# A change to a kernel

A Trainium2 kernel in Tile. Each change is traced through the code before it is run; then its result is given, and at the end why.

## The inputs

From the reference program:

~~~python
D_MODEL = 2048
BATCH = 1
SEQ = 256
DEPTH = 1
EPS = 1e-6
A_HEADS = 16
A_KV_HEADS = 4
A_HEAD_DIM = 64
A_WIDTH = A_HEADS * A_HEAD_DIM
A_KV_WIDTH = A_KV_HEADS * A_HEAD_DIM
WINDOW = 128
BLOCK = 128
ROT_DIM = A_HEAD_DIM // 4
ROPE_THETA = 500000.0
B_HEADS = 8
B_KEY_DIM = 128
B_VAL_DIM = 128
B_KEY_WIDTH = B_HEADS * B_KEY_DIM
B_WIDTH = B_HEADS * B_VAL_DIM
CHUNK = 64
FF_DIM = 5632
PLE_DIM = 256
SPLITS = (A_WIDTH, A_KV_WIDTH, A_KV_WIDTH, B_KEY_WIDTH, B_KEY_WIDTH, B_WIDTH, B_WIDTH, D_MODEL, D_MODEL)
IN_DIM = A_WIDTH + 2 * A_KV_WIDTH + 2 * B_KEY_WIDTH + 2 * B_WIDTH + 2 * D_MODEL
kernel_name = "hybrid_swa_sink_hgrn2_macaron_ple"
_drawn_inputs = setup_inputs
def setup_inputs(seed: int = 0) -> dict:
    key = jax.random.key(seed)
    ks = jax.random.split(key, 24)
    def nrm(k, shape, fan_in):
        return jax.random.normal(k, shape, jnp.float32) * fan_in ** -0.5
    def gain(k, shape):
        return 1.0 + 0.02 * jax.random.normal(k, shape, jnp.float32)
    return {
        "x": jax.random.normal(ks[0], (BATCH, SEQ, D_MODEL), jnp.float32),
        "p": jax.random.normal(ks[1], (DEPTH, BATCH, SEQ, PLE_DIM), jnp.float32),
        "positions": jnp.broadcast_to(jnp.arange(SEQ, dtype=jnp.int32), (BATCH, SEQ)),
        "ffn1_norm": gain(ks[2], (DEPTH, D_MODEL)),
        "ffn1_w_gate": nrm(ks[3], (DEPTH, D_MODEL, FF_DIM), D_MODEL),
        "ffn1_w_up": nrm(ks[4], (DEPTH, D_MODEL, FF_DIM), D_MODEL),
        "ffn1_w_down": nrm(ks[5], (DEPTH, FF_DIM, D_MODEL), FF_DIM),
        "mix_norm": gain(ks[6], (DEPTH, D_MODEL)),
        "w_in": nrm(ks[7], (DEPTH, D_MODEL, IN_DIM), D_MODEL),
        "attn_sinks": 0.5 * jax.random.normal(ks[8], (DEPTH, A_HEADS), jnp.float32),
        "hgrn_lower_bound": 0.1 * jax.random.normal(ks[9], (DEPTH + 1, B_KEY_WIDTH), jnp.float32),
        "hgrn_norm": gain(ks[10], (DEPTH, B_WIDTH)),
        "w_up_a": nrm(ks[11], (DEPTH, A_WIDTH, D_MODEL), A_WIDTH),
        "w_up_b": nrm(ks[12], (DEPTH, B_WIDTH, D_MODEL), B_WIDTH),
        "w_out": nrm(ks[13], (DEPTH, D_MODEL, D_MODEL), D_MODEL),
        "ffn2_norm": gain(ks[14], (DEPTH, D_MODEL)),
        "ffn2_w_gate": nrm(ks[15], (DEPTH, D_MODEL, FF_DIM), D_MODEL),
        "ffn2_w_up": nrm(ks[16], (DEPTH, D_MODEL, FF_DIM), D_MODEL),
        "ffn2_w_down": nrm(ks[17], (DEPTH, FF_DIM, D_MODEL), FF_DIM),
        "ple_norm": gain(ks[18], (DEPTH, D_MODEL)),
        "ple_w_gate": nrm(ks[19], (DEPTH, D_MODEL, D_MODEL), D_MODEL),
        "ple_w_proj": nrm(ks[20], (DEPTH, PLE_DIM, D_MODEL), PLE_DIM),
        "final_norm": gain(ks[21], (D_MODEL,)),
    }
def setup_inputs(seed=0):
    import zlib
    import numpy as np
    out = dict(_drawn_inputs(seed))
    spreads = {}
    factors = {'ffn1_norm': 6.663,
     'mix_norm': 6.206,
     'attn_sinks': 200.0,
     'hgrn_lower_bound': 8.0,
     'hgrn_norm': 24.31,
     'ffn2_norm': 25.191,
     'ple_norm': 200.0,
     'final_norm': 21.088,
     'p': 3.05,
     'ple_w_gate': 13.026,
     'ple_w_proj': 3.04}
    for name, (base, spread) in spreads.items():
        noise = np.random.default_rng([zlib.crc32(name.encode()), seed]).standard_normal(out[name].shape)
        drawn = base * np.exp(spread * noise) if base else spread * noise
        out[name] = __import__('jax').numpy.asarray(drawn.astype(out[name].dtype))
    for name, factor in factors.items():
        out[name] = (out[name] * factor).astype(out[name].dtype)
    return out
~~~

## The kernel

This version passes the check below. Parts that the changes do not touch are left out, as marked.

~~~python
import math
from contextlib import ExitStack
import numpy as np
import concourse.bass as bass
import concourse.tile as tile
from concourse import mybir
from concourse._compat import with_exitstack
F32 = mybir.dt.float32
F32R = mybir.dt.float32r
I32 = mybir.dt.int32
U8 = mybir.dt.uint8
AF = mybir.ActivationFunctionType
ALU = mybir.AluOpType
AX = mybir.AxisListType
P = 128
D = 2048
S = 256
KC = D // P
FF = 5632
EPS = 1e-6
LEVELS = (1, 2, 4, 8, 16, 32, 64)
AHEAD = 4
LEAD = 3
ACTS = 23
PRIO = 3000
class Operands:
    def __init__(self):
        self.plain, self.roles = {}, {}
    def plain_at(self, k):
        return self.plain[k // 4][k // 2 % 2][:, k % 2]
class Weights:
    def __init__(self, tc, pool, order, aps):
        self.tc, self.nc, self.pool = tc, tc.nc, pool
        self.order, self.aps = order, aps
        self.done = 0
        self.loaded = 0
        self.raws = {}
        self.used = 0
        self.ready = {}
        self.delayed = []
        self.queues = [[], []]
    def later(self, n, fn):
        self.delayed.append([n, fn])
    def pump(self):
        for d in self.delayed:
            d[0] -= 1
        due = [d for d in self.delayed if d[0] <= 0]
        self.delayed = [d for d in self.delayed if d[0] > 0]
        for _, fn in due:
            fn()
        for q, width in zip(self.queues, (1, 2)):
# ... lines 52 to 56 left out
    def drain(self):
        while self.delayed or any(self.queues):
            self.pump()
    def tile(self, tag, i, bufs, dt=F32R):
        return self.pool.tile([P, 1024], dt, tag=tag, name=f"{tag}{i}", bufs=bufs)
    def load(self, parts=1):
# ... lines 63 to 65 left out
        if key[0] == "S":
            _, first, second, q, role = key
            if role > 3:
                return
            (name, nb), kg = ((first, 2 * q), (first, 2 * q + 1), (second, 2 * q + 1), (second, 2 * q))[role]
            idx = (kg, nb)
        else:
            name, idx = key
        src = self.aps[name]
        for j in idx:
            src = src[j]
        with self.tc.high_priority(offset=PRIO if i > 12 else 0):
            raw = self.raws[i] = self.tile("raw", i, 8, F32)
            n = 1024 // parts
            for p in range(parts):
                c = slice(p * n, (p + 1) * n)
                self.nc.sync.dma_start(raw[:, c], src[:, c])
    def prep(self, parts=1):
        nc = self.nc
        i = self.done
        self.done += 1
        while self.loaded < min(i + 1 + (LEAD if i > 12 else 0), len(self.order)):
            self.load(parts)
        key = self.order[i]
        add = lambda out, a, b: nc.vector.tensor_tensor(out, a, b, op=ALU.add)
        with self.tc.high_priority(offset=PRIO if i > 12 else 0):
            role = key[-1] if key[0] == "S" else 0
            raws = [self.raws.get(i - role + k) for k in range(4)]
            src = raws[(0, 1, 2, 0, 2, 3, 1)[role]]
            if role == 3:
                b11, b21, b22, b12 = raws
                add(b22, b12, b22)
                add(b12, b11, b12)
                add(b11, b11, b22)
            elif role == 6:
                add(raws[1], raws[1], raws[0])
            hi, lo = self.tile("whi", i, 5), self.tile("wlo", i, 5)
            n = 1024 // parts
            for p in range(parts):
                c = slice(p * n, (p + 1) * n)
                nc.scalar.copy(hi[:, c], src[:, c])
                nc.vector.tensor_tensor(lo[:, c], src[:, c], hi[:, c].bitcast(F32), op=ALU.subtract)
        if key[0] != "S":
            del self.raws[i]
        elif role == 6:
            for k in range(4):
                del self.raws[i - 6 + k]
        self.ready[i] = (hi, lo)
    def next(self, key):
        i = self.used
        assert self.order[i] == key, (self.order[i], key)
        self.used += 1
        while self.done < min(i + 1 + AHEAD, len(self.order)):
            self.prep()
        self.pump()
        return self.ready.pop(i)
FF_SLICES = (((0, 3), (0, 2)), ((3, 5), (2, 4)), ((5, 7), (4, 6)), ((7, 9), (6, 8)), ((9, 11), (8, 11)))
PATTERN = "PSPS"
PAIRS = ("w_i", "w_og", "w_qa")
MIX = (("fq", 0), ("kv", 0), ("fq", 1), ("fq", 2), ("fq", 3))
GATES = ((0, 1), (), (2,), (3,))
LATE = (3, 3, 3, 2)
def weight_order():
    order = []
    def add(name, *idx):
        order.append((name, tuple(idx)))
    def block(name, nb, kg1=8, kg0=0):
        for kg in range(kg0, kg1):
            add(name, kg, nb)
    def ffn(n):
        for (a, b), (da, db) in FF_SLICES:
            for c in range(a, b):
                g, u = f"ffn{n}_gate", f"ffn{n}_up"
                if n == 1 and c == 0:
                    block(g, c)
                    block(u, c)
                    continue
                for q, kind in enumerate(PATTERN):
                    if kind == "S":
                        order.extend(("S", (g, c), (u, c), q, role) for role in range(7))
                    else:
                        order.extend((v, (2 * q + k, c)) for k in range(2) for v in (g, u))
            for nb in range(4):
                block(f"ffn{n}_down", nb, 2 * db, 2 * da)
    def pair(first, second):
        for q, kind in enumerate(PATTERN):
            if kind == "S":
                order.extend(("S", first, second, q, role) for role in range(7))
            else:
                order.extend((name, (2 * q + k, nb)) for k in range(2) for name, nb in (first, second))
    ffn(1)
    for name in PAIRS:
        pair((name, 0), (name, 1))
    for what, j in MIX:
        if what == "fq":
            for h in (2 * j, 2 * j + 1):
                for w in ("w_f", "w_q"):
                    for hh in range(2):
                        add(w, h, hh)
        else:
            block("w_kv", j)
    for nb in range(4):
        for g in GATES[nb]:
            block("w_ga", g)
            block("w_gb", g)
        block("w_ua", nb, 4)
        block("w_ub", nb, 4)
    for nb in (0, 2):
        pair(("w_out", nb), ("w_out", nb + 1))
    ffn(2)
    block("ple_proj", 0, 1)
    block("ple_proj", 1, 1)
    pair(("ple_gate", 0), ("ple_gate", 1))
    for nb in (2, 3):
        block("ple_proj", nb, 1)
        block("ple_gate", nb)
    return order
@with_exitstack
def decoder_layer(ctx: ExitStack, tc: tile.TileContext, io, out):
    nc = tc.nc
    const = ctx.enter_context(tc.tile_pool(name="const", bufs=1))
    sb = ctx.enter_context(tc.tile_pool(name="sb", bufs=1))
    psum = ctx.enter_context(tc.tile_pool(name="psum", bufs=1, space=bass.MemoryType.PSUM))
    def acc(name):
        return psum.tile([P, 512], F32, tag="acc", name=name, bufs=4)
    def misc(shape, name):
        return psum.tile(shape, F32, tag="misc", name=name, bufs=4)
    counter = [0]
    def uid(s):
        counter[0] += 1
        return f"{s}_{counter[0]}"
    def atile(shape=(P, 2, 2, S), dt=F32R, name="act"):
        return sb.tile(list(shape), dt, tag="act", name=uid(name), bufs=ACTS)
    def etile(shape=(P, 512), name="e"):
        return sb.tile(list(shape), F32, tag="e", name=uid(name), bufs=4)
    def gtile(shape=(P, 2, S), name="g"):
        return sb.tile(list(shape), F32, tag="g", name=uid(name), bufs=3)
    ident = const.tile([P, P], F32, name="ident")
    vecs = const.tile([P, 72], F32, name="vecs")
    ones = const.tile([P, P], F32, name="ones")
    nhalf = const.tile([P, 4], F32, name="nhalf")
    nc.gpsimd.memset(nhalf, -0.5)
    nc.gpsimd.memset(ones, 1.0)
    warm = const.tile([P, 4], F32, name="warm")
    nc.scalar.activation(warm, nhalf, AF.Silu)
    nc.scalar.dma_start(vecs, io["vecs"])
    gains = {n: vecs[:, i * KC:(i + 1) * KC] for i, n in enumerate(("ffn1", "mix", "ffn2", "ple"))}
    hgain = vecs[:, 64:72]
    x = [[sb.tile([P, 512], F32, tag=f"x{t}{nb}", name=f"x{t}{nb}") for nb in range(4)] for t in range(2)]
    W = Weights(tc, sb, weight_order(), io)
    def new_hT(stage):
        return [atile(name=f"hT{stage}") for _ in range(8)]
    def split_scaled(dst, src, g, vector=False):
        if vector:
            nc.vector.tensor_scalar(dst[:, 0], src, g, None, op0=ALU.mult)
        else:
            nc.scalar.activation(dst[:, 0], src, AF.Copy, scale=g)
        nc.vector.scalar_tensor_tensor(dst[:, 1], src, g, dst[:, 0].bitcast(F32), op0=ALU.mult, op1=ALU.subtract)
    def square_sum(ss, src):
        junk = etile([P, 512], name="junk")
        nc.scalar.activation(junk[:, 0:src.shape[1]], src, AF.Square, accum_out=ss)
    def inv_rms(ss, stage):
        r = const.tile([P, ss.shape[1]], F32, name=f"rstd{stage}")
        nc.vector.tensor_reduce(r, ss, axis=AX.X, op=ALU.add)
        nc.vector.tensor_scalar(r, r, 1.0 / D, EPS, op0=ALU.mult, op1=ALU.add)
        nc.gpsimd.tensor_tensor(r, r, nhalf[:, 0:ss.shape[1]], op=ALU.pow)
        return r
    def broadcast_cols(r, stage):
        dg = gtile([P, 2, P], name="dg")
        ps = misc([P, S], uid("rb"))
        for t in range(2):
            nc.vector.tensor_scalar(dg[:, t], ident, r[:, t:t + 1], None, op0=ALU.mult)
            nc.tensor.matmul(ps[:, t * P:(t + 1) * P], ones, dg[:, t], start=True, stop=True)
        rB = sb.tile([P, S], F32, tag="rB", name=f"rB{stage}", bufs=1)
        nc.scalar.copy(rB, ps)
        return rB
    def block_a(name, nb, stat, kgs=8, kg0=0, bank=acc):
        ps = [bank(uid("pa")) for _ in range(2)]
        for j in range(kgs):
            parts = [v.rearrange("p (c n) -> p c n", c=2) for v in W.next((name, (kg0 + j, nb)))]
            mm_a(ps, parts, stat, j, (0, 1), j == kgs - 1)
        return ps
    def mm_a(ps, parts, stat, j, ts, last, cols=slice(0, 512)):
        hi, lo = (v[:, :, cols] for v in parts)
        for c in range(2):
            ks = stat(2 * j + c)
            for t in ts:
                tok = slice(t * P, (t + 1) * P)
                nc.tensor.matmul(ps[t], ks[:, 0, tok], hi[:, c], start=(j == 0 and c == 0), stop=False)
                nc.tensor.matmul(ps[t], ks[:, 1, tok], hi[:, c], start=False, stop=False)
        for c in range(2):
            ks = stat(2 * j + c)
            for t in ts:
                tok = slice(t * P, (t + 1) * P)
                nc.tensor.matmul(ps[t], ks[:, 0, tok], lo[:, c], start=False, stop=(last and c == 1))
    def chunk_b(name, f, mov, halves=2):
        ps = acc(uid("pb"))
        for j in range(halves):
            hi, lo = W.next((name, (f, j)))
            hi, lo = (v.rearrange("p (c n) -> p c n", c=8) for v in (hi, lo))
            for c0 in (0, 4):
                k = 8 * j + c0
                mm_b(ps, hi[:, c0:c0 + 4], lo[:, c0:c0 + 4], lambda c: mov(k + c), k == 0, k + 4 == 8 * halves)
        return ps
    def mm_b(ps, hi, lo, mov, first, last):
        for c in range(4 - last):
            nc.tensor.matmul(ps, hi[:, c], mov(c), start=(first and c == 0), stop=False)
        for c in range(4):
            nc.tensor.matmul(ps[:, 0:S], lo[:, c], mov(c)[:, 0], start=False, stop=False)
        if last:
            nc.tensor.matmul(ps, hi[:, 3], mov(3), start=False, stop=True)
    def evac_b(dst, ps, rB=None):
        nc.scalar.copy(dst, ps[:, S:2 * S])
        nc.vector.tensor_tensor(dst, ps[:, 0:S], dst, op=ALU.add)
        if rB is not None:
            nc.vector.tensor_tensor(dst, dst, rB, op=ALU.mult)
    def split(dst, src):
        nc.scalar.copy(dst[:, 0], src)
        nc.vector.tensor_tensor(dst[:, 1], src, dst[:, 0].bitcast(F32), op=ALU.subtract)
    def transpose_split(dst, srcs, kp):
        pt = misc([P, 2, S], uid("tp"))
        for c in range(2):
            for t in range(2):
                i = 2 * kp + c
                nc.tensor.transpose(pt[:, c, t * P:(t + 1) * P], srcs[t][:, i * P:(i + 1) * P], ident)
        with tc.high_priority(offset=PRIO + 1000):
            nc.scalar.copy(dst[:, :, 0], pt)
            nc.vector.tensor_tensor(dst[:, :, 1], pt, dst[:, :, 0].bitcast(F32), op=ALU.subtract)
    def transposed(srcs, kp, name):
        pt = misc([P, 2, S], uid(name))
        for c in range(2):
            for t in range(2):
                i = 2 * kp + c
                nc.tensor.transpose(pt[:, c, t * P:(t + 1) * P], srcs[t][:, i * P:(i + 1) * P], ident)
        return pt
    def scaled_parts(A, q, s, gain, kind):
        xs = [etile(name="xs") for _ in range(2)]
        for t in range(2):
            nc.scalar.activation(xs[t], x[t][q], AF.Copy, scale=s[:, t:t + 1])
        A.plain[q] = [atile(name="ap") for _ in range(2)]
        if kind == "S":
            full = [atile([P, 4, 2, P], F32, name="af") for _ in range(2)]
            quarter = full[0].rearrange("p (k c) t n -> p k c t n", k=2)
        for kp in range(2):
            pt = transposed(xs, kp, "tx")
            for c in range(2):
                f = 4 * q + 2 * kp + c
                if kind == "P":
                    split_scaled(A.plain[q][kp][:, c], pt[:, c], gain[:, f:f + 1])
                else:
                    nc.scalar.activation(quarter[:, kp, c], pt[:, c].rearrange("p (t n) -> p t n", t=2), AF.Copy, scale=gain[:, f:f + 1])
            if kind == "S":
                v = quarter[:, kp].rearrange("p c t n -> p c (t n)")
                dst = A.plain[q][kp]
                nc.scalar.copy(dst[:, :, 0], v)
                nc.vector.tensor_tensor(dst[:, :, 1], v, dst[:, :, 0].bitcast(F32), op=ALU.subtract)
        if kind == "P":
            return
        A.roles[q] = sum_parts(A, q, quarter, full[1])
    def role_parts(A, q):
        full, sums = (atile([P, 4, 2, P], F32, name="af") for _ in range(2))
        quarter = full.rearrange("p (k c) t n -> p k c t n", k=2)
        for kp in range(2):
            v = A.plain[q][kp].bitcast(F32)
            nc.vector.tensor_tensor(quarter[:, kp].rearrange("p c t n -> p c (t n)"), v[:, :, 0], v[:, :, 1], op=ALU.add)
        A.roles[q] = sum_parts(A, q, quarter, sums)
    def sum_parts(A, q, quarter, sums):
        a11, a21, a12, a22 = (quarter[:, k, :, t] for k in range(2) for t in range(2))
        a5, a6, a7, a3 = (sums[:, i] for i in range(4))
        for o, u, v in ((a5, a21, a22), (a6, a11, a5), (a7, a21, a11), (a3, a12, a6)):
            nc.vector.tensor_tensor(o, u, v, op=ALU.subtract)
        hi, lo = (atile([P, 4, 2, P], name="as") for _ in range(2))
        nc.scalar.copy(hi, sums)
        nc.vector.tensor_tensor(lo, sums, hi.bitcast(F32), op=ALU.subtract)
        raw = lambda k, t: lambda c: tuple(A.plain[q][k][:, c, h, t * P:(t + 1) * P] for h in range(2))
        mix = lambda i: lambda c: (hi[:, i, c], lo[:, i, c])
        return (raw(0, 0), raw(1, 0), mix(3), mix(1), mix(2), mix(0), raw(1, 1))
    def strassen_group(first, second, A, pattern, post):
        banks = {}
        done = {}
        P1, P2, Q3, Q6, Q7, Q5, P4, PE_ = range(8)
        def bank(i):
            if i not in banks:
                banks[i] = (acc if i < 4 else misc)(*((uid("ps"),) if i < 4 else ([P, 512], uid("ps"))))
            return banks[i]
        def todo(i):
            return 6 * pattern.count("S") * (i < 7) + 12 * pattern.count("P") * (i in (P2, Q3, P4, PE_))
        def mm(i, stat, mov):
            done[i] = done.get(i, 0) + 1
            nc.tensor.matmul(bank(i), stat, mov, start=done[i] == 1, stop=done[i] == todo(i))
        def tt(out, b, other, op=ALU.add):
            nc.vector.tensor_tensor(out, banks[b], other, op=op)
        def evict():
            while steps and all(done.get(b) == todo(b) for b in steps[0][0]):
                steps.pop(0)[1]()
        g, u, tmp = (atile([P, 2, 512], F32, name="ff") for _ in range(3))
        p1, v2 = tmp[:, 0], tmp[:, 1]
        steps = {
            "p1": ((P1,), lambda: nc.scalar.copy(p1, banks[P1])),
            "g0": ((P1, P2), lambda: (tt(g[:, 0], P2, p1), post(g, 0, 0))),
            "v2": ((P1, Q6), lambda: tt(v2, Q6, p1, ALU.subtract)),
            "v3": ((Q6, Q7), lambda: tt(g[:, 1], Q7, v2)),
            "w": ((Q6, Q5), lambda: tt(u[:, 0], Q5, v2)),
            "v4": ((Q7, Q5), lambda: tt(u[:, 1], Q5, g[:, 1])),
            "g1": ((P4, Q5), lambda: (tt(g[:, 1], P4, g[:, 1], ALU.subtract), post(g, 1, 0))),
            "u0": ((Q3, Q5), lambda: (tt(u[:, 0], Q3, u[:, 0]), post(u, 0, 1))),
            "u1": ((PE_, Q5), lambda: (tt(u[:, 1], PE_, u[:, 1]), post(u, 1, 1))),
        }
        by_end = "p1 g0 v2 v3 w v4 u0 u1 g1" if pattern[-1] == "S" else "p1 v2 v3 w v4 g0 g1 u0 u1"
        steps = [steps[k] for k in by_end.split()]
        for q, kind in enumerate(pattern):
            if kind == "S":
                for role in range(7):
                    hi, lo = (v.rearrange("p (c n) -> p c n", c=2) for v in W.next(("S", first, second, q, role)))
                    for c in range(2):
                        sh, sl = A.roles[q][role](c)
                        mm(role, sh, hi[:, c])
                        mm(role, sl, hi[:, c])
                    for c in range(2):
                        mm(role, A.roles[q][role](c)[0], lo[:, c])
                    evict()
            else:
                for k in range(2):
                    for (name, nb), (b0, b1) in ((first, (P2, P4)), (second, (Q3, PE_))):
                        hi, lo = (v.rearrange("p (c n) -> p c n", c=2) for v in W.next((name, (2 * q + k, nb))))
                        for c in range(2):
                            for t, b in enumerate((b0, b1)):
                                tok = slice(t * P, (t + 1) * P)
                                mm(b, A.plain[q][k][:, c, 0, tok], hi[:, c])
                                mm(b, A.plain[q][k][:, c, 1, tok], hi[:, c])
                        for c in range(2):
                            for t, b in enumerate((b0, b1)):
                                mm(b, A.plain[q][k][:, c, 0, t * P:(t + 1) * P], lo[:, c])
                        evict()
        assert not steps
        return g, u
    def ffn(n, A, hT, r_of, on_block):
        stat = lambda k: hT[k // 2][:, k % 2]
        acts, es = {}, {}
        def to_act(c, kp):
            acts[2 * c + kp] = at = atile()
            transpose_split(at, [es[c][:, t] for t in range(2)], kp)
        def between(c, b):
            if c + 1 < b:
                acts.update({2 * c: None, 2 * c + 1: None})
                for kp in range(2):
                    W.later(3 + kp, lambda kp=kp: to_act(c, kp))
        for (a, b), (da, db) in FF_SLICES:
            for c in range(a, b):
                gate, up = f"ffn{n}_gate", f"ffn{n}_up"
                if n == 1 and c == 0:
                    pg = block_a(gate, c, stat)
                    e = es[c] = atile([P, 2, 512], F32, name="ff")
                    for t in range(2):
                        nc.scalar.copy(e[:, t], pg[t])
                    pu = block_a(up, c, stat)
                    r = r_of()
                    for t in range(2):
                        nc.scalar.activation(e[:, t], e[:, t], AF.Silu, scale=r[:, t:t + 1])
                        nc.vector.scalar_tensor_tensor(e[:, t], pu[t], r[:, t:t + 1], e[:, t], op0=ALU.mult, op1=ALU.mult)
                    between(c, b)
                    continue
                def silu(g, t, second):
                    if second:
                        return
                    nc.scalar.activation(g[:, t], g[:, t], AF.Silu, scale=1.0 if n == 1 else r_of()[:, t:t + 1])
                e, u = strassen_group((gate, c), (up, c), A, PATTERN, silu)
                for t in range(2):
                    if n == 1:
                        nc.vector.tensor_tensor(e[:, t], u[:, t], e[:, t], op=ALU.mult)
                    else:
                        nc.vector.scalar_tensor_tensor(e[:, t], u[:, t], r_of()[:, t:t + 1], e[:, t], op0=ALU.mult, op1=ALU.mult)
                es[c] = e
                between(c, b)
            late = []
            for c in range(da, b):
                for kp in range(2):
                    if 2 * c + kp in acts:
                        continue
                    late.append(lambda c=c, kp=kp: to_act(c, kp))
            for i, fn in enumerate(late):
                if i < 2:
                    fn()
                else:
                    W.later(i - 1, fn)
            for nb in range(4):
                ps = block_a(f"ffn{n}_down", nb, lambda k: acts[k // 2 + 2 * da][:, k % 2], 2 * (db - da), 2 * da)
                for t in range(2):
                    nc.vector.scalar_tensor_tensor(x[t][nb], ps[t], 0.5, x[t][nb], op0=ALU.mult, op1=ALU.add)
                if db == 11:
                    on_block(nb)
    def scaled_stage(stage, gain, first=3):
        ss = const.tile([P, 2, 4], F32, name=f"ss{stage}")
        s3 = const.tile([P, 2], F32, name=f"s3{stage}")
        v3 = const.tile([P, 2], F32, name=f"v3{stage}")
        A, left = Operands(), []
        def on_block(nb):
            for t in range(2):
                square_sum(ss[:, t, nb:nb + 1], x[t][nb])
            if nb == first - 1:
                nc.vector.tensor_reduce(v3, ss[:, :, 0:first], axis=AX.X, op=ALU.add)
                nc.vector.tensor_scalar(v3, v3, 1.0 / (512 * first), EPS, op0=ALU.mult, op1=ALU.add)
                nc.gpsimd.tensor_tensor(s3, v3, nhalf[:, 0:2], op=ALU.pow)
                nc.vector.tensor_tensor(v3, v3, s3, op=ALU.mult)
                for q in range(first):
                    W.later(1 + 2 * q, lambda q=q: scaled_parts(A, q, s3, gain, PATTERN[q]))
            if nb == 3:
                r = inv_rms(ss, stage)
                nc.vector.tensor_tensor(r, r, v3, op=ALU.mult)
                left.append(r)
                for q in range(first, 4):
                    W.later(q - 1, lambda q=q: scaled_parts(A, q, s3, gain, PATTERN[q]))
        return A, on_block, left
    hT = new_hT("f1")
    ss = const.tile([P, 2, 4], F32, name="ssf1")
    def load_xt(i):
        xt = gtile(name="xt")
        nc.sync.dma_start(xt, io["xT"][:, 2 * i:2 * i + 2, :])
        for c in range(2):
            k = 2 * i + c
            split_scaled(hT[k // 2][:, k % 2], xt[:, c], gains["ffn1"][:, k:k + 1], vector=(c == 1 and i < 3))
    def load_in_order(dst, src):
        tc.keep_in_program_order(nc.sync.dma_start(dst, src))
    load_xt(0)
    W.prep(parts=2)
    load_xt(1)
    for i in range(2, 5):
        W.prep()
        load_xt(i)
    for i in range(5, 8):
        W.later(i - 4, lambda i=i: load_xt(i))
    def load_x(t, nb):
        load_in_order(x[t][nb], io["x"][t, nb])
        square_sum(ss[:, t, nb:nb + 1], x[t][nb])
    load_in_order(ident, io["ident"])
    for nb in range(4):
        for t in range(2):
            W.later(2 + nb, lambda t=t, nb=nb: load_x(t, nb))
    first = []
    def r_first():
        if not first:
            first.append(inv_rms(ss, "f1"))
        return first[0]
    lmask = const.tile([P, 8, 64], U8, name="lmask")
    pmask = const.tile([P, P], U8, name="pmask")
    cpT = const.tile([P, 2, P], F32, name="cpT")
    sink = const.tile([P, 16], F32, name="sink")
    neg = const.tile([P, 1], F32, name="neg")
    hlb = const.tile([P, 8, 2], F32, name="hlb")
    pos = const.tile([P, 2], I32, name="pos")
    freq = const.tile([P, 8], F32, name="freq")
    lb = const.tile([P, 8], F32, name="lb")
    omlb = const.tile([P, 8], F32, name="omlb")
    cs = const.tile([P, 2, 2, 16], F32, name="cs")
    wides = []
    def load_mix_constants():
        for t_, n_ in ((cpT, "cpT"), (sink, "sink"), (hlb, "hlb"), (pos, "pos"), (freq, "freq")):
            load_in_order(t_, io[n_])
        nc.gpsimd.memset(neg, -3.0e38)
        wides.append(atile([P, 640], I32, name="wide"))
        load_in_order(wides[0], io["masks"])
    def mix_constants():
        nc.vector.tensor_copy(lmask.rearrange("p a s -> p (a s)"), wides[0][:, 0:512])
        nc.vector.tensor_copy(pmask, wides[0][:, 512:640])
        lmx = const.tile([P, 8], F32, name="lmx")
# ... lines 531 to 537 left out
        ang = const.tile([P, 2, 8], F32, name="ang")
        rnd = const.tile([P, 2, 8], F32, name="rnd")
        big = const.tile([P, 2, 8], F32, name="big")
        part = const.tile([P, 2, 8], F32, name="part")
        posf = const.tile([P, 2], F32, name="posf")
# ... lines 543 to 546 left out
        pieces = []
        rest = two_pi
        for _ in range(5):
# ... lines 550 to 554 left out
        magic = 12582912.0
        def turns(dst, src, mul):
            nc.vector.tensor_scalar(dst, src, 1.0 / (two_pi * mul), magic, op0=ALU.mult, op1=ALU.add)
            nc.vector.tensor_scalar(dst, dst, -magic, None, op0=ALU.add)
        def less(a, src, n, mul, i):
            nc.vector.scalar_tensor_tensor(a, n, -pieces[i] * mul, src, op0=ALU.mult, op1=ALU.add)
        turns(big, ang, 4096.0)
# ... lines 562 to 579 left out
    mA, on_block, mrs = scaled_stage("mx", gains["mix"])
# ... lines 581 to 584 left out
    mr = mrs[0]
    rB = []
    W.later(4, lambda: rB.append(broadcast_cols(mr, "mx")))
    mov_h = mA.plain_at
    def nat(ps, func=AF.Copy):
        d = atile([P, 2, 512], F32, name="nat")
        for t in range(2):
            nc.scalar.activation(d[:, t], ps[t], func, scale=mr[:, t:t + 1])
        return d
    out_b = [None] * 4
    out_a = [None] * 4
    def rope(q, t, heads):
        v = q.rearrange("p (h d) -> p h d", d=64)[:, 0:heads, 0:16]
        tmp = gtile([P, 2, 8, 16], name="rope")
        for i in range(2):
            nc.vector.tensor_tensor(tmp[:, i, 0:heads], v, cs[:, t, i].unsqueeze(1).to_broadcast([P, heads, 16]), op=ALU.mult)
        nc.vector.tensor_tensor(v[:, :, 0:8], tmp[:, 0, 0:heads, 0:8], tmp[:, 1, 0:heads, 8:16], op=ALU.subtract)
        nc.vector.tensor_tensor(v[:, :, 8:16], tmp[:, 0, 0:heads, 8:16], tmp[:, 1, 0:heads, 0:8], op=ALU.add)
    kvn = []
    kT = []
    def kv_block(ps):
        kds = []
        both = nat(ps)
        for t in range(2):
            n = both[:, t]
            kvn.append(n)
            rope(n, t, 4)
            kd = etile([P, 4, 2, 64], name="kd")
            nc.vector.tensor_copy(kd, n[:, 0:256].rearrange("p (h d) -> p h d", d=64).unsqueeze(2).to_broadcast([P, 4, 2, 64]))
            kds.append(kd)
        yield
        yield
        k2 = atile(dt=F32, name="kT")
        kT.extend(k2[:, i] for i in range(2))
        for t in range(2):
            pt = misc([P, 4, P], uid("kt"))
            for g in range(4):
                nc.tensor.transpose(pt[:, g], kds[t][:, g].rearrange("p a d -> p (a d)"), ident)
            for i in range(2):
                nc.scalar.copy(kT[i][:, :, t * P:(t + 1) * P], pt[:, 2 * i:2 * i + 2])
            yield
    def q_block(both, j):
        ns = [both[:, t] for t in range(2)]
        for t in range(2):
            rope(ns[t], t, 8)
        yield
        yield
        q2 = atile(dt=F32, name="qT")
        qT = [q2[:, i] for i in range(2)]
        for t in range(2):
            pt = misc([P, 4, P], uid("qt"))
            for i in range(4):
                nc.tensor.transpose(pt[:, i], ns[t][:, i * P:(i + 1) * P], ident)
            for i in range(2):
                nc.scalar.copy(qT[i][:, :, t * P:(t + 1) * P], pt[:, 2 * i:2 * i + 2])
            yield
        for i in range(2):
            for t in range(2):
                W.queues[1].append(attend(qT[i], 2 * j + i, t))
    def attend(qT, g, t):
# ... lines 645 to 660 left out
        st = sb.tile([P, 4, 4], F32, tag="stat", name=uid("st"), bufs=4)
        snk = sink[:, 4 * g:4 * g + 4]
        mx, sm, es = st[:, 0], st[:, 1], st[:, 2]
        nc.vector.tensor_reduce(mx, s, axis=AX.X, op=ALU.max)
# ... lines 665 to 700 left out
    def hgrn_scores(z, j):
# ... lines 702 to 706 left out
        nc.scalar.activation(zf, zf, AF.Sigmoid, scale=-1.0)
# ... lines 708 to 714 left out
        sc = sb.tile([P, 4, 64], F32, tag="sc", name=uid("sc"), bufs=2)
        sT = zs[:, 1].rearrange("p a (b c) -> p (a b) c", c=P)
        sX = sb.tile([P, 2, P], F32, tag="sX", name=uid("sX"), bufs=4)
# ... lines 718 to 752 left out
        ps = misc([P, 2, P], uid("lx"))
# ... lines 754 to 757 left out
    def hgrn_out(j):
        sT, sX = sTs.pop(j)
        po = misc([P, 4, P], uid("ho"))
        nb = j // 2
        col = [slice(((2 * j + i) % 4) * P, ((2 * j + i) % 4) * P + P) for i in range(2)]
        for i in range(2):
            nc.tensor.matmul(po[:, 2 * i], sT[:, 2 * i], vb[nb][:, 0, col[i]], start=True, stop=True)
            nc.tensor.matmul(po[:, 2 * i + 1], sT[:, 2 * i + 1], vb[nb][:, 1, col[i]], start=True, stop=False)
            nc.tensor.matmul(po[:, 2 * i + 1], sX[:, i], vb[nb][:, 0, col[i]], start=False, stop=True)
        o = etile([P, 4, P], name="ho")
        ss = sb.tile([P, 4], F32, tag="hss", name=uid("hss"), bufs=2)
        for i in range(4):
            nc.scalar.activation(o[:, i], po[:, i], AF.Square, accum_out=ss[:, i:i + 1])
        nc.vector.tensor_scalar(ss, ss, 1.0 / P, EPS, op0=ALU.mult, op1=ALU.add)
        nc.gpsimd.tensor_tensor(ss, ss, nhalf, op=ALU.pow)
        for i in range(4):
            nc.vector.scalar_tensor_tensor(o[:, i], po[:, i], ss[:, i:i + 1], og[nb][:, i % 2, col[i // 2]], op0=ALU.mult, op1=ALU.mult)
        yield
        yield
        yield
        pt = misc([P, 2, S], uid("hp"))
        for i in range(4):
            nc.tensor.transpose(pt[:, i // 2, (i % 2) * P:(i % 2) * P + P], o[:, i], ident)
        out_b[j] = atile(name="ob")
        for i in range(2):
            h = 2 * j + i
            split_scaled(out_b[j][:, i], pt[:, i], hgain[:, h:h + 1])
    pairs = {}
    for name in PAIRS:
        def post(d, t, second, func=AF.Silu if name == "w_og" else AF.Copy):
            nc.scalar.activation(d[:, t], d[:, t], func, scale=mr[:, t:t + 1])
        pairs[name] = strassen_group((name, 0), (name, 1), mA, PATTERN, post)
    vb, og = pairs["w_i"], pairs["w_og"]
    mA.roles.clear()
    for what, j in MIX:
        if what == "fq":
            z = atile(dt=F32, name="z")
            for i in range(2):
                pf = chunk_b("w_f", 2 * j + i, mov_h)
                pq = chunk_b("w_q", 2 * j + i, mov_h)
                evac_b(z[:, 0, i], pf, rB[0])
                evac_b(z[:, 1, i], pq, rB[0])
            W.queues[0].extend((hgrn_scores(z, j), hgrn_out(j)))
        else:
            W.queues[1].append(kv_block(block_a("w_kv", j, mov_h)))
            W.queues[1].extend(q_block(pairs["w_qa"][i], i) for i in range(2))
    mO = Operands()
    sga, sgb = {}, {}
    A2, on_block, left2 = scaled_stage("f2", gains["ffn2"], 2)
    for nb in range(4):
        for g in GATES[nb]:
            sga[g] = nat(block_a("w_ga", g, mov_h), AF.Sigmoid)
            sgb[g] = nat(block_a("w_gb", g, mov_h), AF.Sigmoid)
        if nb == 0:
            W.drain()
        a, b = sga.pop(nb), sgb.pop(nb)
        e = [etile(name="mg") for _ in range(2)]
        pa = block_a("w_ua", nb, lambda k: out_a[k // 2][:, k % 2], 4)
        for t in range(2):
            nc.vector.tensor_tensor(e[t], pa[t], a[:, t], op=ALU.mult)
        pb = block_a("w_ub", nb, lambda k: out_b[k // 2][:, k % 2], 4)
        for t in range(2):
            nc.vector.tensor_tensor(b[:, t], pb[t], b[:, t], op=ALU.mult)
            nc.vector.tensor_tensor(e[t], e[t], b[:, t], op=ALU.add)
        mO.plain[nb] = [atile(name="mT") for _ in range(2)]
        for kp in range(2):
            W.later(LATE[nb] + kp, lambda nb=nb, e=e, kp=kp: transpose_split(mO.plain[nb][kp], e, kp))
        if PATTERN[nb] == "S":
            W.later(LATE[nb] + 2, lambda nb=nb: role_parts(mO, nb))
    for nb in (0, 2):
        def merged(d, t, second, nb=nb):
            nc.vector.tensor_tensor(x[t][nb + second], d[:, t], x[t][nb + second], op=ALU.add)
        strassen_group(("w_out", nb), ("w_out", nb + 1), mO, PATTERN, merged)
        on_block(nb)
        on_block(nb + 1)
    pA, on_block, prs = scaled_stage("pl", gains["ple"])
    ffn(2, A2, None, lambda: left2[0], on_block)
    praw = gtile(name="praw")
    nc.scalar.dma_start(praw, io["pT"])
    pT = atile(name="pT")
    for c in range(2):
        split(pT[:, c], praw[:, c])
    fn = []
    for i in range(2):
        f_ = atile([P, 2, 512], F32, name="fn")
        for c in range(2):
            nc.scalar.dma_start(f_[:, c], io["fn"][:, (2 * i + c) * 512:(2 * i + c + 1) * 512])
            fn.append(f_[:, c])
    ss = const.tile([P, 2, 5], F32, name="ssend")
    hstat = pA.plain_at
    def gate_add(t, nb, pg, pp, c):
        sg = gtile([P, 512], name="sgp")
        nc.scalar.activation(sg[:, c], pg, AF.Sigmoid, scale=pr[:, t:t + 1])
        nc.vector.tensor_tensor(sg[:, c], pp, sg[:, c], op=ALU.mult)
        nc.vector.tensor_tensor(x[t][nb][:, c], sg[:, c], x[t][nb][:, c], op=ALU.add)
    pr = prs[0]
    proj = []
    for nb in range(2):
        pp = block_a("ple_proj", nb, lambda k: pT[:, k], kgs=1, bank=lambda n: misc([P, 512], n))
        proj.append(atile([P, 2, 512], F32, name="pp"))
        for t in range(2):
            nc.scalar.copy(proj[nb][:, t], pp[t])
    def gated(d, t, nb):
        nc.scalar.activation(d[:, t], d[:, t], AF.Sigmoid, scale=pr[:, t:t + 1])
        nc.vector.tensor_tensor(d[:, t], proj[nb][:, t], d[:, t], op=ALU.mult)
        nc.vector.tensor_tensor(x[t][nb], d[:, t], x[t][nb], op=ALU.add)
        square_sum(ss[:, t, nb:nb + 1], x[t][nb])
        nc.vector.tensor_tensor(x[t][nb], x[t][nb], fn[nb], op=ALU.mult)
    strassen_group(("ple_gate", 0), ("ple_gate", 1), pA, PATTERN, gated)
    for nb in range(2, 3):
        pp = block_a("ple_proj", nb, lambda k: pT[:, k], kgs=1, bank=lambda n: misc([P, 512], n))
        pg = block_a("ple_gate", nb, hstat)
        for t in range(2):
            gate_add(t, nb, pg[t], pp[t], slice(0, 512))
            square_sum(ss[:, t, nb:nb + 1], x[t][nb])
            nc.vector.tensor_tensor(x[t][nb], x[t][nb], fn[nb], op=ALU.mult)
    pp = block_a("ple_proj", 3, lambda k: pT[:, k], kgs=1, bank=lambda n: misc([P, 512], n))
    quads = [[(acc(uid("pa")) if t == 0 else misc([P, 512], uid("pa")))[:, 0:256] for _ in range(2)] for t in range(2)]
    halves = [slice(0, 256), slice(256, 512)]
    pieces = []
    for j in range(8):
        hi, lo = W.next(("ple_gate", (j, 3)))
        pieces.append([v.rearrange("p (c n) -> p c n", c=2) for v in (hi, lo)])
        if j < 4:
            for c in range(2):
                mm_a([quads[t][c] for t in range(2)], pieces[j], hstat, j, (0, 1), False, halves[c])
    for t in range(2):
        for c, cols in enumerate(halves):
            for j in range(4, 8):
                mm_a([q[c] for q in quads], pieces[j], hstat, j, (t,), j == 7, cols)
            with tc.high_priority(offset=2000):
                gate_add(t, 3, quads[t][c], pp[t][:, cols], cols)
        for c, cols in enumerate(halves):
            square_sum(ss[:, t, 3 + c:4 + c], x[t][3][:, cols])
            nc.vector.tensor_tensor(x[t][3][:, cols], x[t][3][:, cols], fn[3][:, cols], op=ALU.mult)
        r = inv_rms(ss[:, t:t + 1], f"end{t}")
        for nb in range(4):
            rows = out[t * P:(t + 1) * P, nb * 512:(nb + 1) * 512]
            if nb % 2 == 0:
                nc.vector.tensor_scalar(x[t][nb], x[t][nb], r[:, 0:1], None, op0=ALU.mult)
            else:
                nc.scalar.activation(x[t][nb], x[t][nb], AF.Copy, scale=r[:, 0:1])
            nc.sync.dma_start(rows, x[t][nb])
def _pack_a(w):
    k, n = w.shape
    return w.reshape(k // 256, 2, P, n // 512, 512).transpose(0, 3, 2, 1, 4).reshape(k // 256, n // 512, P, 1024)
def _pack_b(w):
    k, f = w.shape
    return w.reshape(k // 1024, 8, P, f // P, P).transpose(3, 0, 2, 1, 4).reshape(f // P, k // 1024, P, 1024)
def _masks():
    i = np.arange(P)
    s, t = i[:, None] % 64, i[None, 0:64]
    lm = [s == t]
    for l in LEVELS:
        lm.append((s // (2 * l) == t // (2 * l)) & (s % (2 * l) < l) & (t % (2 * l) >= l))
    lm = np.concatenate(lm + [i[None, :] > i[:, None]], axis=1).astype(np.int32)
    cp = np.stack([i[:, None] <= i[None, :], i[:, None] > i[None, :]], 1).astype(np.float32)
    return lm, cp
def _layout(a):
# ... lines 917 to 919 left out
    d["x"] = x.reshape(2, P, 4, 512).transpose(0, 2, 1, 3)
    d["xT"] = x.T.reshape(KC, P, S).transpose(1, 0, 2)
    d["pT"] = a["p"][0, 0].T.reshape(2, P, S).transpose(1, 0, 2)
    d["pos"] = a["positions"][0].reshape(2, P).T
    cols = [a[n][0].reshape(KC, P).T for n in ("ffn1_norm", "mix_norm", "ffn2_norm", "ple_norm")]
    d["vecs"] = np.concatenate(cols + [a["hgrn_norm"][0].reshape(8, P).T], axis=1)
    for n in (1, 2):
# ... lines 927 to 951 left out
def kernel(**inputs):
# ... lines 953 to 955 left out
    arrays, io = {}, {}
    for name, arr in _layout(inputs).items():
        arrays[f"in_{name}"] = arr
        io[name] = nc.dram_tensor(f"in_{name}", arr.shape, mybir.dt.from_np(arr.dtype), kind="ExternalInput").ap()
    out = nc.dram_tensor("out_0", (S, D), F32, kind="ExternalOutput").ap()
# ... lines 961 to 965 left out
~~~

## The check

Each version is built for the chip and then run in the instruction-level simulator with its race detector on. The run must end, and the outputs must be finite and agree with the reference within bounds. A version can fail by a data race, a semaphore race, a deadlock, NaN or inf, wrong values, a read of memory that it has not written, or a refusal by the build. The simulator fills memory that was never written with NaN and refuses most reads of bytes that still belong to an earlier tile. Tile gives a tile its slot at its first write; tiles of one tag take their slots in the order in which the code first writes them, while other ready work may be reordered; a deadlock over slots is found when the kernel is built.

## Change 1, to the kernel above

~~~diff
--- before.py
+++ after.py
@@ -79,7 +79,9 @@
             n = 1024 // parts
             for p in range(parts):
                 c = slice(p * n, (p + 1) * n)
-                self.nc.sync.dma_start(raw[:, c], src[:, c])
+                dma = self.nc.sync.dma_start(raw[:, c], src[:, c])
+                if i < 2:
+                    self.tc.keep_in_program_order(dma)
     def prep(self, parts=1):
         nc = self.nc
         i = self.done
@@ -124,7 +126,6 @@
 PAIRS = ("w_i", "w_og", "w_qa")
 MIX = (("fq", 0), ("kv", 0), ("fq", 1), ("fq", 2), ("fq", 3))
 GATES = ((0, 1), (), (2,), (3,))
-LATE = (3, 3, 3, 2)
 def weight_order():
     order = []
     def add(name, *idx):
@@ -170,8 +171,8 @@
             block("w_gb", g)
         block("w_ua", nb, 4)
         block("w_ub", nb, 4)
-    for nb in (0, 2):
-        pair(("w_out", nb), ("w_out", nb + 1))
+    for nb in range(4):
+        block("w_out", nb)
     ffn(2)
     block("ple_proj", 0, 1)
     block("ple_proj", 1, 1)
@@ -321,25 +322,16 @@
                 nc.vector.tensor_tensor(dst[:, :, 1], v, dst[:, :, 0].bitcast(F32), op=ALU.subtract)
         if kind == "P":
             return
-        A.roles[q] = sum_parts(A, q, quarter, full[1])
-    def role_parts(A, q):
-        full, sums = (atile([P, 4, 2, P], F32, name="af") for _ in range(2))
-        quarter = full.rearrange("p (k c) t n -> p k c t n", k=2)
-        for kp in range(2):
-            v = A.plain[q][kp].bitcast(F32)
-            nc.vector.tensor_tensor(quarter[:, kp].rearrange("p c t n -> p c (t n)"), v[:, :, 0], v[:, :, 1], op=ALU.add)
-        A.roles[q] = sum_parts(A, q, quarter, sums)
-    def sum_parts(A, q, quarter, sums):
         a11, a21, a12, a22 = (quarter[:, k, :, t] for k in range(2) for t in range(2))
-        a5, a6, a7, a3 = (sums[:, i] for i in range(4))
+        a5, a6, a7, a3 = (full[1][:, i] for i in range(4))
         for o, u, v in ((a5, a21, a22), (a6, a11, a5), (a7, a21, a11), (a3, a12, a6)):
             nc.vector.tensor_tensor(o, u, v, op=ALU.subtract)
         hi, lo = (atile([P, 4, 2, P], name="as") for _ in range(2))
-        nc.scalar.copy(hi, sums)
-        nc.vector.tensor_tensor(lo, sums, hi.bitcast(F32), op=ALU.subtract)
+        nc.scalar.copy(hi, full[1])
+        nc.vector.tensor_tensor(lo, full[1], hi.bitcast(F32), op=ALU.subtract)
         raw = lambda k, t: lambda c: tuple(A.plain[q][k][:, c, h, t * P:(t + 1) * P] for h in range(2))
         mix = lambda i: lambda c: (hi[:, i, c], lo[:, i, c])
-        return (raw(0, 0), raw(1, 0), mix(3), mix(1), mix(2), mix(0), raw(1, 1))
+        A.roles[q] = (raw(0, 0), raw(1, 0), mix(3), mix(1), mix(2), mix(0), raw(1, 1))
     def strassen_group(first, second, A, pattern, post):
         banks = {}
         done = {}
@@ -454,7 +446,7 @@
                     nc.vector.scalar_tensor_tensor(x[t][nb], ps[t], 0.5, x[t][nb], op0=ALU.mult, op1=ALU.add)
                 if db == 11:
                     on_block(nb)
-    def scaled_stage(stage, gain, first=3):
+    def scaled_stage(stage, gain):
         ss = const.tile([P, 2, 4], F32, name=f"ss{stage}")
         s3 = const.tile([P, 2], F32, name=f"s3{stage}")
         v3 = const.tile([P, 2], F32, name=f"v3{stage}")
@@ -462,25 +454,26 @@
         def on_block(nb):
             for t in range(2):
                 square_sum(ss[:, t, nb:nb + 1], x[t][nb])
-            if nb == first - 1:
-                nc.vector.tensor_reduce(v3, ss[:, :, 0:first], axis=AX.X, op=ALU.add)
-                nc.vector.tensor_scalar(v3, v3, 1.0 / (512 * first), EPS, op0=ALU.mult, op1=ALU.add)
+            if nb == 2:
+                nc.vector.tensor_reduce(v3, ss[:, :, 0:3], axis=AX.X, op=ALU.add)
+                nc.vector.tensor_scalar(v3, v3, 1.0 / 1536, EPS, op0=ALU.mult, op1=ALU.add)
                 nc.gpsimd.tensor_tensor(s3, v3, nhalf[:, 0:2], op=ALU.pow)
                 nc.vector.tensor_tensor(v3, v3, s3, op=ALU.mult)
-                for q in range(first):
+                for q in range(3):
                     W.later(1 + 2 * q, lambda q=q: scaled_parts(A, q, s3, gain, PATTERN[q]))
             if nb == 3:
                 r = inv_rms(ss, stage)
                 nc.vector.tensor_tensor(r, r, v3, op=ALU.mult)
                 left.append(r)
-                for q in range(first, 4):
-                    W.later(q - 1, lambda q=q: scaled_parts(A, q, s3, gain, PATTERN[q]))
+                W.later(2, lambda: scaled_parts(A, 3, s3, gain, PATTERN[3]))
         return A, on_block, left
     hT = new_hT("f1")
     ss = const.tile([P, 2, 4], F32, name="ssf1")
     def load_xt(i):
         xt = gtile(name="xt")
-        nc.sync.dma_start(xt, io["xT"][:, 2 * i:2 * i + 2, :])
+        dma = nc.sync.dma_start(xt, io["xT"][:, 2 * i:2 * i + 2, :])
+        if i < 3:
+            tc.keep_in_program_order(dma)
         for c in range(2):
             k = 2 * i + c
             split_scaled(hT[k // 2][:, k % 2], xt[:, c], gains["ffn1"][:, k:k + 1], vector=(c == 1 and i < 3))
@@ -801,9 +794,9 @@
         else:
             W.queues[1].append(kv_block(block_a("w_kv", j, mov_h)))
             W.queues[1].extend(q_block(pairs["w_qa"][i], i) for i in range(2))
-    mO = Operands()
+    mT = {}
     sga, sgb = {}, {}
-    A2, on_block, left2 = scaled_stage("f2", gains["ffn2"], 2)
+    A2, on_block, left2 = scaled_stage("f2", gains["ffn2"])
     for nb in range(4):
         for g in GATES[nb]:
             sga[g] = nat(block_a("w_ga", g, mov_h), AF.Sigmoid)
@@ -819,17 +812,14 @@
         for t in range(2):
             nc.vector.tensor_tensor(b[:, t], pb[t], b[:, t], op=ALU.mult)
             nc.vector.tensor_tensor(e[t], e[t], b[:, t], op=ALU.add)
-        mO.plain[nb] = [atile(name="mT") for _ in range(2)]
         for kp in range(2):
-            W.later(LATE[nb] + kp, lambda nb=nb, e=e, kp=kp: transpose_split(mO.plain[nb][kp], e, kp))
-        if PATTERN[nb] == "S":
-            W.later(LATE[nb] + 2, lambda nb=nb: role_parts(mO, nb))
-    for nb in (0, 2):
-        def merged(d, t, second, nb=nb):
-            nc.vector.tensor_tensor(x[t][nb + second], d[:, t], x[t][nb + second], op=ALU.add)
-        strassen_group(("w_out", nb), ("w_out", nb + 1), mO, PATTERN, merged)
+            mT[2 * nb + kp] = m = atile(name="mT")
+            W.later(3 + kp, lambda m=m, e=e, kp=kp: transpose_split(m, e, kp))
+    for nb in range(4):
+        ps = block_a("w_out", nb, lambda k: mT[k // 2][:, k % 2])
+        for t in range(2):
+            nc.vector.tensor_tensor(x[t][nb], ps[t], x[t][nb], op=ALU.add)
         on_block(nb)
-        on_block(nb + 1)
     pA, on_block, prs = scaled_stage("pl", gains["ple"])
     ffn(2, A2, None, lambda: left2[0], on_block)
     praw = gtile(name="praw")
@@ -872,32 +862,42 @@
             square_sum(ss[:, t, nb:nb + 1], x[t][nb])
             nc.vector.tensor_tensor(x[t][nb], x[t][nb], fn[nb], op=ALU.mult)
     pp = block_a("ple_proj", 3, lambda k: pT[:, k], kgs=1, bank=lambda n: misc([P, 512], n))
-    quads = [[(acc(uid("pa")) if t == 0 else misc([P, 512], uid("pa")))[:, 0:256] for _ in range(2)] for t in range(2)]
     halves = [slice(0, 256), slice(256, 512)]
+    whole = acc(uid("pa"))
+    parts1 = [(acc if c == 0 else misc)(*((uid("pa"),) if c == 0 else ([P, 512], uid("pa"))))[:, 0:256] for c in range(2)]
     pieces = []
     for j in range(8):
         hi, lo = W.next(("ple_gate", (j, 3)))
         pieces.append([v.rearrange("p (c n) -> p c n", c=2) for v in (hi, lo)])
         if j < 4:
+            mm_a([whole], pieces[j], hstat, j, (0,), False)
             for c in range(2):
-                mm_a([quads[t][c] for t in range(2)], pieces[j], hstat, j, (0, 1), False, halves[c])
-    for t in range(2):
-        for c, cols in enumerate(halves):
-            for j in range(4, 8):
-                mm_a([q[c] for q in quads], pieces[j], hstat, j, (t,), j == 7, cols)
-            with tc.high_priority(offset=2000):
-                gate_add(t, 3, quads[t][c], pp[t][:, cols], cols)
-        for c, cols in enumerate(halves):
-            square_sum(ss[:, t, 3 + c:4 + c], x[t][3][:, cols])
-            nc.vector.tensor_tensor(x[t][3][:, cols], x[t][3][:, cols], fn[3][:, cols], op=ALU.mult)
+                mm_a([None, parts1[c]], pieces[j], hstat, j, (1,), False, halves[c])
+    def finish(t, pg, cols, i):
+        with tc.high_priority(offset=2000):
+            gate_add(t, 3, pg, pp[t][:, cols], cols)
+            square_sum(ss[:, t, 3 + i:4 + i], x[t][3][:, cols])
+            nc.vector.tensor_tensor(y[t][:, cols], x[t][3][:, cols], fn[3][:, cols], op=ALU.mult)
+    def rows_out(t):
         r = inv_rms(ss[:, t:t + 1], f"end{t}")
-        for nb in range(4):
-            rows = out[t * P:(t + 1) * P, nb * 512:(nb + 1) * 512]
-            if nb % 2 == 0:
-                nc.vector.tensor_scalar(x[t][nb], x[t][nb], r[:, 0:1], None, op0=ALU.mult)
+        for nb, src in enumerate((x[t][0], x[t][1], x[t][2], y[t])):
+            if nb < 3:
+                nc.vector.tensor_scalar(src, src, r[:, 0:1], None, op0=ALU.mult)
             else:
-                nc.scalar.activation(x[t][nb], x[t][nb], AF.Copy, scale=r[:, 0:1])
-            nc.sync.dma_start(rows, x[t][nb])
+                nc.scalar.activation(src, src, AF.Copy, scale=r[:, 0:1])
+        for nb, src, queue in ((0, x[t][0], nc.sync), (1, x[t][1], nc.sync), (3, y[t], nc.scalar), (2, x[t][2], nc.scalar)):
+            queue.dma_start(out[t * P:(t + 1) * P, nb * 512:(nb + 1) * 512], src)
+    y = [etile(name="y") for _ in range(2)]
+    nc.vector.memset(ss[:, 0, 4:5], 0.0)
+    for j in range(4, 8):
+        mm_a([whole], pieces[j], hstat, j, (0,), j == 7)
+    finish(0, whole, slice(0, 512), 0)
+    rows_out(0)
+    for c in range(2):
+        for j in range(4, 8):
+            mm_a([None, parts1[c]], pieces[j], hstat, j, (1,), j == 7, halves[c])
+        finish(1, parts1[c], halves[c], c)
+    rows_out(1)
 def _pack_a(w):
     k, n = w.shape
     return w.reshape(k // 256, 2, P, n // 512, 512).transpose(0, 3, 2, 1, 4).reshape(k // 256, n // 512, P, 1024)
~~~

### Trace

**Step 1. The diff, hunk by hunk.**
- `load`: the raw DMAs for i = 0 and 1 are marked with `keep_in_program_order`; tag "raw", sync queue.
- `LATE` goes; the weight order of `w_out` becomes four plain blocks.
- `role_parts` and `sum_parts` go; the body of the latter is folded into `scaled_parts`; tag "act".
- `scaled_stage` loses `first`; the three-block estimate is fixed.
- `load_xt`: marked for i < 3; tag "g".
- Merge section: `mO` becomes dict `mT`; `w_out` runs through `block_a`; `on_block` is called per nb.
- Tail: `quads` becomes `whole` and `parts1`; new `finish`, `rows_out`, `y` (tag "e"), a memset, and stores on two queues.

**Step 2. Startup DMAs.** Could the marks produce a cycle over slots? Code order is xt0, w0 in two halves, xt1, w1, xt2, w2, xt3, w3, xt4, then `load_in_order(ident, ...)`. Tag "g" has `bufs=3`, so xt0 to xt2 take fresh slots; "raw" has 8, so w0 and w1 do too. No marked DMA ahead of ident waits for a slot. xt3 waits for the readers of xt0, which need xt0 and `vecs`, and `vecs` comes on the scalar queue. The call form equals `load_in_order`, which also passes the result of `dma_start`. Nothing points backward.

**Step 3. Weight order against consumption.** `block("w_out", nb)` appends `("w_out", (kg, nb))` for kg 0..7. `block_a("w_out", nb, ...)` asks for `(name, (kg0 + j, nb))`, j = 0..7, kg0 = 0. First trip (0,0), middle (3,2), last (7,3): equal in order, so the assert in `next` holds. `ffn(2)` follows in both. The index form `(kg, nb)` is the one the S roles used on the same array, so the layout needs nothing new. For a plain key `role` is 0, `src` is `raws[0]`, and `del self.raws[i]` frees it. Raw tiles at most one plus LEAD 3, under 8.

**Step 4. Are mT tiles written before they are read?** mT[2nb+kp] is written by `W.later(3 + kp, ...)`.
- nb = 0: fires at the third and fourth `next` of `w_ua` nb 1.
- nb = 1 and 2: in the first gate block of nb 2 and 3.
- nb = 3: during `w_out` block 0, in the pumps of j = 2 and j = 3. `block_a` reads mT[j] at trip j, so mT[6] and mT[7] are read at j = 6 and 7.

Every write precedes its read in code. The lambda binds `m`, `e`, `kp` as defaults, so the loop variables do not leak. The keys read, k//2 for k 0..15, are 0..7, all filled.

**Step 5. Act slots (23) in the merge.** By the visible lines: mA.plain 8, out_a up to 4 (its tiles are made in the left-out `attend`), out_b 4.
- nb = 1: 16 + sga/sgb[1] 2 + mT 2 = 20.
- nb = 2: 16 + mT 4 + gates 2 = 22.
- nb = 3: 16 + mT 6 = 22; sga[3] makes 23. sgb[3] is written after the `w_gb` 3 matmuls, the last readers of mA.plain; `w_gb` has its own two acc banks, so it can finish and release 8 tiles.

The same sum for the old code at nb = 2 gives 24 with the two "as" tiles, which does not agree with 23. The difference must lie in the left-out out_a tiles, which then occupy fewer act slots than assumed; the new sum is an upper bound and fits anyway.

**Step 6. Act slots in w_out block 3.** After `on_block(2)`, `scaled_parts` fires at pumps 1, 3, 5. Live: mT 8, q0 2, q1 plain 2 + full 2 + as 2, q2 2 = 18. After block 3 mT is free. q3 comes at the second `next` of ffn2: A2 reaches plain 8 + as 4 + full 2 = 14, plus g, u, tmp = 17. That fits.

**Step 7. The f2 stage in time.** Does ffn2 read A2 before it exists? q0 is made at pump 1 of block 3, before the ffn2 group opens; q1 at pump 3, q2 at pump 5. q3 is made at ffn2's second `next`; its first role comes after 4 + 7 + 4 calls. `left2` is filled by `on_block(3)`, before `r_of()` first runs. The scaling: s3 comes from the mean over 1536, and v3 becomes v3·s3, multiplied into r, so the product undoes s3. The mx and pl stages had this with first = 3, and `q - 1` for q = 3 was already 2.

Misc banks at that moment: ffn2's first `next` wrote only P4; transposes need two in turn; four exist. Q7 and Q5 come later, in q = 1. Closed.

**Step 8. Folded sum_parts.** `quarter` and `full` are bound for kind "S" only, and the code returns first for "P". `full[1][:, i]` takes the place of `sums[:, i]`; its four parts are written by the subtract loop before `nc.scalar.copy(hi, full[1])`. The seven-entry tuple is unchanged.

**Step 9. PSUM at the tail.** `pp` holds two misc; `whole` one acc; parts1[0] one acc, parts1[1] one misc: three misc and two acc of four each. The Trainium skill on PSUM says a first matmul clears the written bits of the whole 2 KiB bank on its quadrants. Do two open groups share a bank? Each tile is a full bank of its own, and the 256-column slices do not share one. Starts: j == 0 and c == 0 once per group; stops at j == 7. `mm_a([None, parts1[c]], ..., (1,), ...)` touches only ps[1]; `[whole]` with (0,) only ps[0]. Widths: 512 against 512, 256 against 256. While `finish(0)` reads `whole`, TensorE writes parts1 in other banks, so the collision rule on that page is not met.

Pieces 4..7 stay live in "whi" and "wlo": four of five slots, and 0..3 are read entirely inside the j loop.

**Step 10. finish and rows_out.** `y` is bound before the first call. Who writes y? y[0] all 512 columns in `finish(0)`; y[1] as two halves, both before `rows_out(1)`. Tag "e" has 4 slots: y takes two, the junk tiles rotate through the others, each released after its own activation.

Could unwritten bytes of `ss` be read? `inv_rms(ss[:, 0:1])` reduces 5 columns: 0 and 1 from `gated`, 2 from the nb 2 loop, 3 from `finish`, 4 from the memset to 0.0. For t = 1, i = 0 and 1 write columns 3 and 4. All written.

Order of values: `square_sum` reads x[t][3] after `gate_add` and before the gain multiply, whose output goes to y, so x[t][3] is not overwritten. x[t][0..2] already carry `fn`. Stores map nb 3 to y[t], others to x[t][nb]. GpSimd's pow touches SBUF only. VectorE in `gate_add` has one PSUM tensor input, pp.

**Step 11. Queue order at the end.** The stores on the scalar queue wait for VectorE's scaling of x[t][2] and ScalarE's of y[t]. Those need r, which needs ScalarE squares earlier in the code; no later ScalarE work is required. Tile's semaphores carry these edges, as all go through tiles. Output blocks are disjoint.

**Step 12. Weighing.** No step ended in a fault. The riskiest new access is the reduction over ss column 4 for t = 0, which `nc.vector.memset(ss[:, 0, 4:5], 0.0)` closes; next is the act count of 23 at sga[3], which the release of mA after `w_gb` 3 relieves. The forecast is that the version passes, with the remaining doubt on slot counts in left-out lines.

Verdict before the run: it passes the check (chance of passing: 90 in 100).

### Result

The version passed the check. It also gave the right result on a Trainium2 chip.

## Why change 1 passed

A near version deadlocked:

~~~text
DeadlockException: Deadlock detected!
Tile ff_542_9840 (needed by I-10125, InstTensorTensor from kernel.py::370) is waiting for a slot of tag 'act' of pool 'sb' (bufs=27); all of that tag's slots are held by ap_269_5770, ap_270_5771, ap_275_5830, ap_276_5831, ap_285_5900, ap_286_5901, ap_298_5992, ap_299_5993, as_281_5856, as_282_5857, as_304_6018, as_305_6019, as_553_9944, as_554_9945, ff_544_9842, mT_530_9666, mT_531_9667, mT_540_9838, mT_541_9839, oa_378_7671, oa_404_7926, oa_430_8233, oa_456_8498, ob_385_7746, ob_455_8493, ob_498_9046, ob_522_9490.
[cut]
~~~

From that version to this one (the hunks that bear on the fault; 9 others are left out):

~~~diff
--- before.py
+++ after.py
@@ -22,5 +22,5 @@
 AHEAD = 4
 LEAD = 3
-ACTS = 27
+ACTS = 23
 PRIO = 3000
 class Operands:
@@ -167,13 +168,10 @@
     for nb in range(4):
         for g in GATES[nb]:
-            if g < 2:
-                block("w_ga", g)
-                block("w_gb", g)
-            else:
-                pair(("w_ga", g), ("w_gb", g))
+            block("w_ga", g)
+            block("w_gb", g)
         block("w_ua", nb, 4)
         block("w_ub", nb, 4)
-    for nb in (0, 2):
-        pair(("w_out", nb), ("w_out", nb + 1))
+    for nb in range(4):
+        block("w_out", nb)
     ffn(2)
     block("ple_proj", 0, 1)
@@ -335,23 +323,14 @@
         if kind == "P":
             return
-        A.roles[q] = sum_parts(A, q, quarter, full[1])
-    def role_parts(A, q):
-        full, sums = (atile([P, 4, 2, P], F32, name="af") for _ in range(2))
-        quarter = full.rearrange("p (k c) t n -> p k c t n", k=2)
-        for kp in range(2):
-            v = A.plain[q][kp].bitcast(F32)
-            nc.vector.tensor_tensor(quarter[:, kp].rearrange("p c t n -> p c (t n)"), v[:, :, 0], v[:, :, 1], op=ALU.add)
-        A.roles[q] = sum_parts(A, q, quarter, sums)
-    def sum_parts(A, q, quarter, sums):
         a11, a21, a12, a22 = (quarter[:, k, :, t] for k in range(2) for t in range(2))
-        a5, a6, a7, a3 = (sums[:, i] for i in range(4))
+        a5, a6, a7, a3 = (full[1][:, i] for i in range(4))
         for o, u, v in ((a5, a21, a22), (a6, a11, a5), (a7, a21, a11), (a3, a12, a6)):
             nc.vector.tensor_tensor(o, u, v, op=ALU.subtract)
         hi, lo = (atile([P, 4, 2, P], name="as") for _ in range(2))
-        nc.scalar.copy(hi, sums)
-        nc.vector.tensor_tensor(lo, sums, hi.bitcast(F32), op=ALU.subtract)
+        nc.scalar.copy(hi, full[1])
+        nc.vector.tensor_tensor(lo, full[1], hi.bitcast(F32), op=ALU.subtract)
         raw = lambda k, t: lambda c: tuple(A.plain[q][k][:, c, h, t * P:(t + 1) * P] for h in range(2))
         mix = lambda i: lambda c: (hi[:, i, c], lo[:, i, c])
-        return (raw(0, 0), raw(1, 0), mix(3), mix(1), mix(2), mix(0), raw(1, 1))
+        A.roles[q] = (raw(0, 0), raw(1, 0), mix(3), mix(1), mix(2), mix(0), raw(1, 1))
     def strassen_group(first, second, A, pattern, post):
         banks = {}
@@ -802,6 +782,5 @@
         pairs[name] = strassen_group((name, 0), (name, 1), mA, PATTERN, post)
     vb, og = pairs["w_i"], pairs["w_og"]
-    for nb in range(4):
-        W.later(2 + nb, lambda nb=nb: x_out(nb))
+    mA.roles.clear()
     for what, j in MIX:
         if what == "fq":
@@ -816,21 +795,13 @@
             W.queues[1].append(kv_block(block_a("w_kv", j, mov_h)))
             W.queues[1].extend(q_block(pairs["w_qa"][i], i) for i in range(2))
-    mO = Operands()
+    mT = {}
     sga, sgb = {}, {}
-    A2, on_block, left2 = scaled_stage("f2", gains["ffn2"], 2)
+    A2, on_block, left2 = scaled_stage("f2", gains["ffn2"])
     for nb in range(4):
         for g in GATES[nb]:
-            if g < 2:
-                sga[g] = nat(block_a("w_ga", g, mov_h), AF.Sigmoid)
-                sgb[g] = nat(block_a("w_gb", g, mov_h), AF.Sigmoid)
-                continue
-            def gate(d, t, second):
-                nc.scalar.activation(d[:, t], d[:, t], AF.Sigmoid, scale=mr[:, t:t + 1])
-            sga[g], sgb[g] = strassen_group(("w_ga", g), ("w_gb", g), mA, PATTERN, gate)
+            sga[g] = nat(block_a("w_ga", g, mov_h), AF.Sigmoid)
+            sgb[g] = nat(block_a("w_gb", g, mov_h), AF.Sigmoid)
         if nb == 0:
             W.drain()
-        if nb == 3:
-            for b in range(4):
-                W.later(2 + b, lambda b=b: x_in(b))
         a, b = sga.pop(nb), sgb.pop(nb)
         e = [etile(name="mg") for _ in range(2)]
@@ -842,15 +813,12 @@
             nc.vector.tensor_tensor(b[:, t], pb[t], b[:, t], op=ALU.mult)
             nc.vector.tensor_tensor(e[t], e[t], b[:, t], op=ALU.add)
-        mO.plain[nb] = [atile(name="mT") for _ in range(2)]
         for kp in range(2):
-            W.later(LATE[nb] + kp, lambda nb=nb, e=e, kp=kp: transpose_split(mO.plain[nb][kp], e, kp))
-        if PATTERN[nb] == "S":
-            W.later(LATE[nb] + 2, lambda nb=nb: role_parts(mO, nb))
-    for nb in (0, 2):
-        def merged(d, t, second, nb=nb):
-            nc.vector.tensor_tensor(x[t][nb + second], d[:, t], x[t][nb + second], op=ALU.add)
-        strassen_group(("w_out", nb), ("w_out", nb + 1), mO, PATTERN, merged)
+            mT[2 * nb + kp] = m = atile(name="mT")
+            W.later(3 + kp, lambda m=m, e=e, kp=kp: transpose_split(m, e, kp))
+    for nb in range(4):
+        ps = block_a("w_out", nb, lambda k: mT[k // 2][:, k % 2])
+        for t in range(2):
+            nc.vector.tensor_tensor(x[t][nb], ps[t], x[t][nb], op=ALU.add)
         on_block(nb)
-        on_block(nb + 1)
     pA, on_block, prs = scaled_stage("pl", gains["ple"])
     ffn(2, A2, None, lambda: left2[0], on_block)
~~~

The narrow place is tag "act" in the merge. Tile's rule that a tile waits for a free slot decides it, and the message shows all 27 held: 8 `ap`, 6 `as`, 4 `mT`, 4 `oa`, 4 `ob` and one `ff`.

The number of the waiting `ff_542` follows those of `mT_540` and `mT_541`, the `mT` tiles of nb = 1, so it is `g`, and the held `ff_544` is `tmp`, of the near version's `strassen_group(("w_ga", g), ("w_gb", g), mA, PATTERN, gate)` at nb = 2. That group takes `g`, `u`, `tmp` while the 8 plain and 4 role tiles of mA are still held. `as_553` and `as_554`, numbered after the group's own tiles, come from `role_parts(mO, nb)` for nb = 1, fired inside the group. The `mT` tiles wait for `w_out`, the `oa` and `ob` tiles for later blocks, and mA's tiles for the gate group of nb = 3 as well, so nothing can free.

Here the gates run through `sga[g] = nat(block_a("w_ga", g, mov_h), AF.Sigmoid)`, so mA's role tiles are dead after the pairs, and `mT` in `block_a("w_out", nb, ...)` needs none. At nb = 2 the sum is 8 + 4 + 4 + 4 + 2 = 22 of 23. At nb = 3 it is 22, `sga[3]` makes 23, and `sgb[3]` follows once the `w_gb` matmuls, which need no act slot, release mA. Without the two mO tiles the near group would have held 25 with `tmp`, and 27 with `g` and `u` (not run).

The trace in hindsight. Step 5 decided it: its 20, 22 and 23 recount, and the release of mA.plain carries `sgb[3]`. The four out_a tiles it took from left-out lines are confirmed by the four `oa` names in the near message.

Step 5 is false in "The difference must lie in the left-out out_a tiles, which then occupy fewer act slots than assumed": out_a holds four. The old 24 at nb = 2 likely resolves because `e[t] = pa * a` needs only `sga[2]`, on acc banks of its own, and frees it for `sgb[2]`.

Step 12 ranks the `ss` memset above the act count; the near run points to the slots. The result settles the startup order, the act count and the tail.

To carry over. When a change moves a block between plain and Strassen form, count the slots of the shared tag at the moment it runs: which operand tiles it still reads, which wait for later blocks, and whether work needing no slot can release some.
